# A change to a kernel

A Trainium2 kernel in Tile for eight cores. Each change is traced through the code before it is run; then its result is given, and at the end why.

## The inputs

From the reference program:

~~~python
D_MODEL = 1024
BATCH = 1
SEQ = 512
DEPTH = 2
HEAD_DIM = 128
N_MEM_TOK = 256
MEM_HEADS = 4
MEM_W = MEM_HEADS * HEAD_DIM
A_GROUPS = ((128, 1), (512, 4), (2048, 16))
N_A_GROUPS = len(A_GROUPS)
A_HEADS = 8
A_W = A_HEADS * HEAD_DIM
B_Q_HEADS = 8
B_KV_HEADS = 2
B_GROUP = B_Q_HEADS // B_KV_HEADS
B_W = B_Q_HEADS * HEAD_DIM
B_KV_W = B_KV_HEADS * HEAD_DIM
MIX_W = A_W
BRANCH_W = MIX_W + MEM_W
IN_A = 3 * N_A_GROUPS * A_W + MEM_W + BRANCH_W
IN_B = B_W + 2 * B_KV_W + MEM_W + BRANCH_W
ROPE_THETA = 500000.0
ROT_DIM_A = HEAD_DIM // 4
AXIAL_THETA = 10000.0
GRID_W = 64
Q_BLOCK = 128
EPS = 1e-6
N_A = (DEPTH + 1) // 2
N_B = DEPTH // 2
kernel_name = 'hybrid_dilated_axial_gqa_encoder'
_drawn_inputs = setup_float32
def setup_float32(seed: int = 0) -> dict:
    key = jax.random.key(0)
    ks = jax.random.split(key, 16)
    nrm = jax.random.normal
    f32 = jnp.float32
    return {
        'x': nrm(ks[0], (BATCH, SEQ, D_MODEL), f32),
        'mem': nrm(ks[1], (BATCH, N_MEM_TOK, D_MODEL), f32),
        'norm_g': 1.0 + 0.01 * nrm(ks[2], (DEPTH, D_MODEL), f32),
        'mem_norm_g': 1.0 + 0.01 * nrm(ks[3], (DEPTH, D_MODEL), f32),
        'w_mem_kv': nrm(ks[4], (DEPTH, D_MODEL, 2 * MEM_W), f32) * D_MODEL ** -0.5,
        'mem_qn_g': 1.0 + 0.01 * nrm(ks[5], (DEPTH, HEAD_DIM), f32),
        'mem_kn_g': 1.0 + 0.01 * nrm(ks[6], (DEPTH, HEAD_DIM), f32),
        'w_out': nrm(ks[7], (DEPTH, BRANCH_W, D_MODEL), f32) * BRANCH_W ** -0.5,
        'w_in_a': nrm(ks[8], (N_A, D_MODEL, IN_A), f32) * D_MODEL ** -0.5,
        'qn_a': 1.0 + 0.01 * nrm(ks[9], (N_A, N_A_GROUPS, HEAD_DIM), f32),
        'kn_a': 1.0 + 0.01 * nrm(ks[10], (N_A, N_A_GROUPS, HEAD_DIM), f32),
        'w_in_b': nrm(ks[11], (N_B, D_MODEL, IN_B), f32) * D_MODEL ** -0.5,
        'qn_b': 1.0 + 0.01 * nrm(ks[12], (N_B, HEAD_DIM), f32),
        'kn_b': 1.0 + 0.01 * nrm(ks[13], (N_B, HEAD_DIM), f32),
    }
def setup_float32(seed=0):
    import zlib
    import numpy as np
    out = dict(_drawn_inputs(seed))
    spreads = {}
    factors = {'norm_g': 8.0,
     'mem_norm_g': 8.0,
     'mem_qn_g': 8.0,
     'mem_kn_g': 8.0,
     'qn_a': 8.0,
     'kn_a': 8.0,
     'qn_b': 8.0,
     'kn_b': 8.0}
    for name, (base, spread) in spreads.items():
        noise = np.random.default_rng([zlib.crc32(name.encode()), seed]).standard_normal(out[name].shape)
        drawn = base * np.exp(spread * noise) if base else spread * noise
        out[name] = __import__('jax').numpy.asarray(drawn.astype(out[name].dtype))
    for name, factor in factors.items():
        out[name] = (out[name] * factor).astype(out[name].dtype)
    return out
def setup_inputs():
    return {k: jnp.asarray(v).astype(jnp.bfloat16) for k, v in setup_float32(0).items()}
~~~

## The kernel

This version passes the check below. Parts that the changes do not touch are left out, as marked.

~~~python
import numpy as np
import concourse.bass as bass
from concourse import mybir
BF = mybir.dt.bfloat16
F32 = mybir.dt.float32
FR = mybir.dt.float32r
FH = mybir.dt.float16
AF = mybir.ActivationFunctionType
ALU = mybir.AluOpType
AX = mybir.AxisListType
RG = [list(range(8))]
EPS = 1e-6
NEG = -1e30
QS = 128.0 ** -0.5
def input_shard_spec():
    return {}
def _bf16(a):
    import ml_dtypes
    return np.ascontiguousarray(np.asarray(a, np.float32).astype(ml_dtypes.bfloat16))
def _angles(pos, dim, theta):
    inv = theta ** (-np.arange(0, dim, 2, dtype=np.float32) / np.float32(dim))
    return pos.astype(np.float32)[:, None] * inv[None, :].astype(np.float32)
def _tables():
    S = 512
# ... lines 25 to 57 left out
def kernel(tc, ins, outs):
    nc = tc.nc
    PE, ACT, DVE, POOL, SP = nc.tensor, nc.scalar, nc.vector, nc.gpsimd, nc.sync
# ... lines 61 to 65 left out
    with tc.sbuf_pool(name="sb", bufs=1) as sb, tc.psum_pool(name="ps", bufs=1) as pp, tc.manual_schedule():
        def psum(tag, bufs, dt=F32, w=512):
            return pp.tile([128, w], dt, name=tag, tag=tag, bufs=bufs)
        onesh = sb.tile([128, 128], FH, name="onesh")
        zh = sb.tile([128, 512], FH, name="zh")
        DVE.memset(zh[:], 0.0)
        DVE.memset(onesh[:], 1.0)
        spin_ = psum("o", 1)
        def spin(n, w=512, t=None):
            t = spin_ if t is None else t
            for _ in range(n):
                PE.matmul(t[:, 0:w], onesh[:], zh[:, 0:w], start=True, stop=True, skip_group_check=True)
# ... lines 78 to 81 left out
        xt = sb.tile([128, 4, 1024], BF, name="xt", tag="xt")
        cbf = sb.tile([128, 768], BF, name="cbf")
        gv1 = sb.tile([16, 128], BF, name="gv1")
        gva = sb.tile([6, 128], BF, name="gva")
        gvb = sb.tile([22, 128], BF, name="gvb")
        c32 = sb.tile([128, 280], F32, name="c32")
        cbfm = sb.tile([128, 516], BF, name="cbfm")
        memt = sb.tile([128, 2, 1024], BF, name="memt")
        rb = sb.tile([128, 256], F32, name="rb")
        xo = sb.tile([128, 512], BF, name="xo")
        ACT.dma_start(out=cbf[:, 0:256], in_=cbfd[:, 0:256])
        ACT.dma_start(out=gv1[:], in_=ins["norm_g"].rearrange("l (j p) -> (l j) p", p=128))
        POOL.dma_start(out=gva[0:3, :], in_=ins["qn_a"][0])
        POOL.dma_start(out=gva[3:6, :], in_=ins["kn_a"][0])
# ... lines 96 to 105 left out
        def load_pair(src3, c0, c1):
            st_ = sb.tile([128, 2, 8, 128], BF, name="stg", tag="stg", bufs=3)
            SP.dma_start(out=st_[:, 0], in_=src3[:, :, bass.ds(c0, 128)])
            SP.dma_start(out=st_[:, 1], in_=src3[:, :, bass.ds(c1, 128)])
            return st_
        def cast(dst, st_, engs=(POOL, POOL)):
            for u in range(2):
                (engs[u].copy if engs[u] is ACT else engs[u].tensor_copy)(dst[:, :, u * 128:u * 128 + 128], st_[:, u])
        def load_wb(name, lo, hi, **kw):
            t = sb.tile([128, 2, 4, hi - lo], BF, name=name, **kw)
            for h in range(2):
                SP.dma_start(out=t[:, h], in_=wbd[:, h, :, lo:hi])
            return t
        wqk_ = sb.tile([128, 3, 8, 256], FR, name="wqk", tag="big")
        wqk = [wqk_[:, g] for g in range(3)]
        wv_ = sb.tile([128, 3, 8, 256], FR, name="wv3", tag="big2")
        wvg, wv23 = wv_[:, 0], wv_[:, 1]
        wmm = sb.tile([128, 8, 256], FR, name="wmm")
        wkv1 = sb.tile([128, 2, 8, 128], BF, name="wkv1")
        hm = (pid_s // 2) * 128
        own = pid_s * 128
        SP.dma_start(out=xt[:, 0, :], in_=x[0, 0:128, :])
        st0 = load_pair(wa, own, own + 3072)
        SP.dma_start(out=xt[:, 1, :], in_=x[0, 128:256, :])
        SP.dma_start(out=c32[:], in_=c32d[:, :])
# ... lines 131 to 137 left out
        kvg16 = sb.tile([128, 8, 256], FH, name="kvg16")
        yg = sb.tile([128, 8, 64], FH, name="yg")
        ymg = sb.tile([128, 8, 64], FH, name="ymg")
        KT = sb.tile([128, 2, 8, 64], FH, name="KT")
        VB = sb.tile([128, 4, 256], FH, name="VB")
        col = tc.collective(replica_groups=RG, shared_outs=[kvg16[:], yg[:], ymg[:], KT[:], VB[:]], sems=4)
        cc = col.__enter__()
        sem_kv, sem_ym, sem_y, sem_b = cc.sems
        ones32 = sb.tile([128, 2], F32, name="ones32")
        POOL.memset(ones32[:], 1.0)
        c40 = sb.tile([128, 1], F32, name="c40")
        POOL.memset(c40[:], 40.0)
        idh = sb.tile([128, 128], FH, name="idh")
        id32 = sb.tile([128, 128], F32, name="id32")
        pair_ = sb.tile([128, 2, 64], F32, name="pair")
        ident32 = id32[:]
        ng32 = sb.tile([128, 2, 8], F32, name="ng32")
        mg32 = sb.tile([128, 2, 8], F32, name="mg32")
        gg = sb.tile([128, 12], F32, name="gg")
        gbr = sb.tile([128, 448], F32, name="gbr")
        TA = sb.tile([128, 4, 3, 2, 32], F32, name="TA", tag="TA")
        TB = sb.tile([128, 4, 3, 2, 32], F32, name="TB", tag="TB")
# ... lines 160 to 164 left out
        junk = sb.tile([128, 1024], BF, name="junk")
        ss = sb.tile([128, 8], F32, name="ss")
        rr = sb.tile([128, 8], F32, name="rr")
        er = sb.tile([128, 8], F32, name="er")
        lnr = sb.tile([128, 8], F32, name="lnr")
        xgT = sb.tile([128, 8, 512], FR, name="xgT", tag="x16")
        def stats(lo, hi):
            DVE.tensor_scalar(ss[:, lo:hi], ss[:, lo:hi], 1.0 / 1024, EPS, op0=ALU.mult, op1=ALU.add)
            ACT.activation(lnr[:, lo:hi], ss[:, lo:hi], AF.Ln)
            ACT.activation(rr[:, lo:hi], lnr[:, lo:hi], AF.Exp, scale=-0.5)
            DVE.tensor_scalar(er[:, lo:hi], ss[:, lo:hi], EPS, None, op0=ALU.mult)
        def xtile(i):
            for jh in range(2):
                t = psum("S" if i % 2 else "tr", 2, BF, 1024)
                for j in range(4):
                    c = (jh * 4 + j) * 128
                    PE.transpose(t[:, j * 128:(j + 1) * 128], xt[:, i, c:c + 128], ident)
                DVE.tensor_tensor(xgT[:, jh * 4:jh * 4 + 4, i * 128:(i + 1) * 128],
                                  t[:, 0:512].rearrange("p (a b) -> p a b", a=4),
                                  ng32[:, 0, jh * 4:jh * 4 + 4].unsqueeze(2).broadcast_to([128, 4, 128]), op=ALU.mult)
        def xsq(i):
            ACT.activation(junk[:], xt[:, i, :], AF.Square, accum_out=ss[:, i:i + 1])
        qT = [sb.tile([128, 512], FR, name=f"qT{g}", tag=f"qT{g}") for g in range(3)]
        kT = [sb.tile([128, 512], FR, name=f"kT{g}", tag=f"kT{g}") for g in range(3)]
        def rstd(dst, src, eps_ap, sc=1.0 / 128):
            DVE.scalar_tensor_tensor(dst, src, sc, eps_ap, op0=ALU.mult, op1=ALU.add)
            ACT.activation(dst, dst, AF.Ln)
            ACT.activation(dst, dst, AF.Exp, scale=-0.5)
        def qk_half(g, tp, t, ps):
            i = tp * 2 + t
            for j in range(8):
                PE.matmul(ps[:, t * 256:t * 256 + 256], xgT[:, j, i * 128:(i + 1) * 128], wqk[g][:, j, :],
                          start=(j == 0), stop=(j == 7))
        def qk_mm(g, tp):
            ps = psum("pj", 3)
            for t in range(2):
                qk_half(g, tp, t, ps)
            return ps
        def qk_sq(ps):
            sq = sb.tile([128, 4], F32, name="sq", tag="sq", bufs=2)
            for u in range(4):
                ACT.activation(junk[:, 0:128], ps[:, u * 128:u * 128 + 128], AF.Square, accum_out=sq[:, u:u + 1])
            return sq
        def qk_rstd(tp, sq):
            rq = sb.tile([128, 4], F32, name="rq", tag="rq", bufs=2)
            rstd(rq[:].rearrange("p (a b) -> p a b", a=2), sq[:].rearrange("p (a b) -> p a b", a=2),
                 er[:, tp * 2:tp * 2 + 2].unsqueeze(2).broadcast_to([128, 2, 2]))
            return rq
        def qk_rope(g, tp, ps, rq):
            qk = sb.tile([128, 2, 2, 128], F32, name="qk", tag="qk", bufs=3)
            DVE.tensor_tensor(qk[:].rearrange("p a b c -> p (a b) c"), ps[:].rearrange("p (a c) -> p a c", a=4),
                              rq[:].unsqueeze(2).broadcast_to([128, 4, 128]), op=ALU.mult)
            r1 = sb.tile([128, 2, 2, 32], F32, name="r1", tag="r1", bufs=2)
            r2 = sb.tile([128, 2, 2, 32], F32, name="r2", tag="r2", bufs=2)
            DVE.tensor_tensor(r1[:], qk[:, :, :, 0:32], TA[:, tp * 2:tp * 2 + 2, g], op=ALU.mult)
            for hf in range(2):
                DVE.tensor_tensor(r2[:, :, :, 16 * hf:16 * hf + 16], qk[:, :, :, 16 - 16 * hf:32 - 16 * hf],
                                  TB[:, tp * 2:tp * 2 + 2, g, :, 16 * hf:16 * hf + 16], op=ALU.mult)
            DVE.tensor_tensor(qk[:, :, :, 0:32], r1[:], r2[:], op=ALU.add)
            return qk
        def qk_tr(g, tp, qk):
            tq = psum("tr", 2)
            for u in range(2):
                for t in range(2):
                    PE.transpose(tq[:, u * 256 + t * 128:u * 256 + t * 128 + 128], qk[:, t, u, :], ident32)
            return tq
        def qk_out(g, tp, tq):
            DVE.tensor_scalar(kT[g][:, tp * 256:tp * 256 + 256], tq[:, 256:512], gg[:, 3 + g:4 + g], None, op0=ALU.mult)
            ACT.activation(qT[g][:, tp * 256:tp * 256 + 256], tq[:, 0:256], AF.Copy, scale=gg[:, g:g + 1])
# ... lines 234 to 236 left out
        def tables(lo, hi, DVE=DVE):
            n = hi - lo
            DVE.tensor_tensor(TAv[:, :, lo:hi], cA[:, 0].unsqueeze(2).broadcast_to([128, 4, n, 32]), g6[:, lo:hi].unsqueeze(1).broadcast_to([128, 4, n, 32]), op=ALU.mult)
            for hf in range(2):
                DVE.tensor_tensor(TBv[:, :, lo:hi, 16 * hf:16 * hf + 16], cA[:, 1, :, 16 * hf:16 * hf + 16].unsqueeze(2).broadcast_to([128, 4, n, 16]),
                                  g6[:, lo:hi, 16 - 16 * hf:32 - 16 * hf].unsqueeze(1).broadcast_to([128, 4, n, 16]), op=ALU.mult)
# ... lines 243 to 288 left out
        SP.dma_start(out=cbf[:, 256:768], in_=cbfd[:, 256:768])
        SP.dma_start(out=cbfm[:], in_=cbfd[:, 768:1284])
        def step(g, tp, old):
            ps = qk_mm(g, tp)
            tq = qk_tr(*old)
            sq = qk_sq(ps)
            rq = qk_rstd(tp, sq)
            qk_out(old[0], old[1], tq)
            return qk_rope(g, tp, ps, rq)
# ... lines 298 to 300 left out
        dsel = sb.tile([128, 4, 128], F32, name="dsel", tag="dsel")
# ... lines 302 to 304 left out
        xm = sb.tile([128, 8, 256], FR, name="xm", tag="xt")
        rm = sb.tile([128, 2], F32, name="rm")
        em = sb.tile([128, 2], F32, name="em")
# ... lines 308 to 313 left out
        SP.dma_start(out=wkv1[:, 0], in_=wk1[:, :, bass.ds(hm, 128)])
        SP.dma_start(out=wkv1[:, 1], in_=wk1[:, :, bass.ds(hm + 512, 128)])
        rres = sb.tile([128, 4], F32, name="rres")
# ... lines 317 to 325 left out
        wbkv = load_wb("wbkv", 1024, 1536)
        vg = sb.tile([128, 4, 256], FH, name="vg", tag="v1")
        v23 = sb.tile([128, 4, 256], FH, name="v23")
        def v_half(i, ps, u):
            o_ = (i % 2) * 256
            for j in range(8):
                lt = xgT[:, j, i::4] if u else xgT[:, j, i * 128:(i + 1) * 128]
                PE.matmul(ps[:, o_:o_ + 256], lt, (wv23 if u else wvg)[:, j, :], start=(j == 0), stop=(j == 7))
        def va_evac(i, ps, eng):
            if eng is ACT:
                for t in range(2):
                    ACT.activation(vg[:, i + t, :], ps[:, t * 256:t * 256 + 256], AF.Copy, scale=rr[:, i + t:i + t + 1])
            else:
                DVE.tensor_tensor(vg[:, i:i + 2, :], ps[:].rearrange("p (a b) -> p a b", a=2),
                                  rr[:, i:i + 2].unsqueeze(2).broadcast_to([128, 2, 256]), op=ALU.mult)
        def vb_evac(i, ps):
            o_ = (i % 2) * 256
            ACT.activation(v23[:, i, :], ps[:, o_:o_ + 256], AF.Copy, scale=rres[:, i:i + 1])
        def sig_a(g_ap, tmp_tag, shape):
            e = sb.tile(shape, F32, name="sgm_" + tmp_tag, tag={"a": "sga", "m": "sgm"}[tmp_tag])
            DVE.tensor_scalar(e[:], g_ap, -1.0, 40.0, op0=ALU.mult, op1=ALU.min)
            return e
        def sig_b(e):
            ACT.activation(e[:], e[:], AF.Exp)
            ACT.activation(e[:], e[:], AF.Ln, bias=1.0)
            ACT.activation(e[:], e[:], AF.Exp, scale=-1.0)
        nM = sb.tile([128, 4], F32, name="nM")
        nM2 = sb.tile([128, 4, 2], F32, name="nM2")
        D = sb.tile([128, 128, 4], BF, name="D", tag="D")
        def smax(d):
            S1 = psum("S", 2)
            PE.matmul(S1[:], ident, mk1(d), start=True, stop=False)
            PE.matmul(S1[:], qT[0][:, d::4], kT[0][:], start=False, stop=True)
            DVE.tensor_reduce(nM2[:, d, 0:1], S1[:], axis=AX.X, op=ALU.max)
            S2 = psum("S", 2)
            PE.matmul(S2[:, 0:256], ident, cbf[:, 256:512], start=True, stop=False, skip_group_check=True)
            for g in (1, 2):
                PE.matmul(S2[:, (g - 1) * 128:g * 128], qT[g][:, d::4], kT[g][:, d::4], start=False, stop=True, skip_group_check=True)
            DVE.tensor_reduce(nM2[:, d, 1:2], S2[:, 0:256], axis=AX.X, op=ALU.max)
            DVE.tensor_reduce(nM[:, d:d + 1], nM2[:, d, :], axis=AX.X, op=ALU.max, negate=True)
            DVE.tensor_scalar(D[:, :, d], ident, nM[:, d:d + 1], None, op0=ALU.mult)
        gsT = sb.tile([128, 512], FH, name="gsT", tag="gsT")
        gs = sb.tile([128, 4, 128], FH, name="gs", tag="gs")
        mT0 = sb.tile([128, 8, 256], FR, name="mT0", tag="mT")
        mT1 = sb.tile([128, 8, 128], FH, name="mT1")
        k0 = sb.tile([128, 256], FR, name="k0")
        v0 = sb.tile([128, 2, 128], FH, name="v0")
        kv16 = sb.tile([128, 2, 128], FH, name="kv16")
        mraw = sb.tile([128, 2, 8, 128], BF, name="mraw", tag="PT")
        def mem_tr(i):
            for jh in range(2):
                t = psum("S", 2, BF, 1024)
                for j in range(4):
                    c = (jh * 4 + j) * 128
                    PE.transpose(t[:, j * 128:(j + 1) * 128], memt[:, i, c:c + 128], ident)
                ACT.copy(mraw[:, i, jh * 4:jh * 4 + 4, :], t[:, 0:512].rearrange("p (a b) -> p a b", a=4))
        def mem_gain(i):
            for l in ((1, 0) if i == 0 else (0,)):
                d_ = mT1[:] if l else mT0[:, :, i * 128:i * 128 + 128]
                POOL.tensor_tensor(d_, mraw[:, i], mg32[:, l, :].unsqueeze(2).broadcast_to([128, 8, 128]), op=ALU.mult)
        def mkv_mm(l, i, ps):
            for j in range(8):
                if l:
                    for u in range(2):
                        PE.matmul(ps[:, u * 128:u * 128 + 128], mT1[:, j, :], wkv1[:, u, j, :], start=(j == 0 and u == 0), stop=(j == 7), skip_group_check=True)
                else:
                    PE.matmul(ps[:, 0:256], mT0[:, j, i * 128:i * 128 + 128], wv_[:, 2, j, :], start=(j == 0), stop=(j == 7))
        def mkv_evac(l, i, ps):
            sq = sb.tile([128, 4], F32, name="sq", tag="sq", bufs=2)
            ACT.activation(junk[:, 0:128], ps[:, 0:128], AF.Square, accum_out=sq[:, 0:1])
            rq = sb.tile([128, 4], F32, name="rq", tag="rq", bufs=2)
            rstd(rq[:, 0:1], sq[:, 0:1], er[:, 4 + i:5 + i])
            km = sb.tile([128, 128], F32, name="km", tag="km", bufs=2)
            return km, lambda: DVE.tensor_scalar(km[:], ps[:, 0:128], rq[:, 0:1], None, op0=ALU.mult)
        def mkv_v(l, i, ps):
            ACT.activation(kv16[:, 1, :] if l else v0[:, i, :], ps[:, 128:256], AF.Copy, scale=rr[:, 4 + i:5 + i])
        def mkv_tr(l, i, km):
            tq = psum("tr", 2)
            PE.transpose(tq[:, 0:128], km[:], ident32)
            DVE.tensor_scalar(kv16[:, 0, :] if l else k0[:, i * 128:i * 128 + 128], tq[:, 0:128], gg[:, 8 + l:9 + l], None, op0=ALU.mult)
# ... lines 406 to 450 left out
        vb_evac(3, pb)
        pq = psum("pj", 3)
        for t in range(2):
            for j in range(8):
                PE.matmul(pq[:, t * 256:t * 256 + 256], xm[:, j, t * 128:(t + 1) * 128], wmm[:, j, :], start=(j == 0), stop=(j == 7))
        Df = D[:].rearrange("p l d -> p (l d)")
        wo0 = sb.tile([128, 12, 1024], BF, name="wo0", tag="big")
        SP.dma_start(out=wo0[:], in_=ins["w_out"][0].rearrange("(j p) c -> p j c", p=128))
        for h in range(2):
            SP.dma_start(out=rb[64 * h:64 * h + 64, :], in_=rbd[bass.ds(pid_s * 64, 64), :])
            SP.dma_start(out=xo[64 * h:64 * h + 64, :], in_=x[0, bass.ds(pid_s * 64, 64), 512 * h:512 * h + 512])
        wbq = load_wb("wbq", 0, 1024, tag="x16")
        gsm = sb.tile([128, 2, 128], FH, name="gsm")
        gsmT = sb.tile([128, 256], FH, name="gsmT")
        qmT = sb.tile([128, 256], FR, name="qmT")
        PT = sb.tile([128, 4, 512], FH, name="PT", tag="PT")
# ... lines 467 to 484 left out
        def pv_mm(i):
            lo = 64 if i == 0 else 0
            hi = 192 if i == 3 else 256
            q0 = 128 * i - 64
            for dst, a1, a2, a3 in ((dn, onesh[:], onesh[:], onesh[:]), (oT, vg[:, i, 0:128], v23[:, i, 0:128], v23[:, i, 128:256])):
                PE.matmul(dst[:, q0 + lo:q0 + hi], a1, PT[:, i, lo:hi], start=(i == 0), stop=False, skip_group_check=True)
                PE.matmul(dst[:, i::4], a2, PT[:, i, 256:384], start=False, stop=False, skip_group_check=True)
                PE.matmul(dst[:, i::4], a3, PT[:, i, 384:512], start=False, stop=(i == 3), skip_group_check=True)
# ... lines 493 to 495 left out
        sq = sb.tile([128, 4], F32, name="sq", tag="sq", bufs=2)
        for t in range(2):
            ACT.activation(junk[:, 0:128], psv[:, t, 0, :], AF.Square, accum_out=sq[:, t:t + 1])
        rq = sb.tile([128, 4], F32, name="rq", tag="rq", bufs=2)
        rstd(rq[:, 0:2], sq[:, 0:2], em[:])
        qm = sb.tile([128, 2, 128], F32, name="qm", tag="qm")
        DVE.tensor_tensor(qm[:], psv[:, :, 0, :], rq[:, 0:2].unsqueeze(2).broadcast_to([128, 2, 128]), op=ALU.mult)
        grm = sb.tile([128, 2, 128], F32, name="grm", tag="grm")
# ... lines 504 to 523 left out
        S = psum("S", 2)
        for t in range(2):
            PE.matmul(S[:, t * 256:t * 256 + 256], qmT[:, t * 128:(t + 1) * 128], k0[:], start=True, stop=True)
        nMm = sb.tile([128, 2], F32, name="nMm")
        DVE.tensor_reduce(nMm[:], S[:, 0:512].rearrange("p (t k) -> p t k", t=2), axis=AX.X, op=ALU.max, negate=True)
        Dm = sb.tile([128, 2, 128], BF, name="Dm", tag="Dm")
# ... lines 530 to 533 left out
        wbg = sb.tile([128, 2, 4, 1536], BF, name="wbg", tag="big2")
        TAB = sb.tile([128, 2, 2, 128], F32, name="TAB", tag="sga")
# ... lines 536 to 542 left out
        PTm = sb.tile([128, 512], FH, name="PTm", tag="PTm")
# ... lines 544 to 564 left out
        ytm = sb.tile([128, 256], F32, name="ytm", tag="qm")
        rdm = sb.tile([128, 256], F32, name="rdm", tag="grm")
        ym = sb.tile([128, 8, 64], FH, name="ym")
# ... lines 568 to 574 left out
        y = sb.tile([128, 512], FH, name="y")
        yt = sb.tile([128, 512], F32, name="yt", tag="dsel")
        rd = [sb.tile([128, 256], F32, name=f"rd{u}", tag=("gr", "TA")[u]) for u in range(2)]
# ... lines 578 to 582 left out
        for u in range(2):
            DVE.tensor_tensor(y[:, u * 256:u * 256 + 256], yt[:, u * 256:u * 256 + 256], rd[u][:], op=ALU.mult)
        n_y = cc.remote_dma_broadcast_einops(yg[:], y[:].rearrange("p (s t) -> p s t", s=8), remote_sem=sem_y, rearrange="R p S f -> S p R f")
        POOL.memset(wbg[:, 0, 0, 0:2], 0.0)
        SP.dma_start(out=wbg[:, 0], in_=wbd[:, 0, :, 2048:3584])
        pm1 = psum("S", 2)
        mkv_mm(1, 0, pm1)
        sspin = psum("S", 2)
        spin(4, t=sspin)
        km1, f1 = mkv_evac(1, 0, pm1)
        f1()
        mkv_v(1, 0, pm1)
        ACT.dma_start(out=wbg[:, 1], in_=wbd[:, 1, :, 2048:3584])
        spin(2, t=sspin)
        mkv_tr(1, 0, km1)
        cc.wait_inc(sem_ym, n_ym, acquire=[ymg[:]])
        yms = sb.tile([128, 4, 64], FH, name="yms")
        POOL.tensor_copy(yms[:].unsqueeze(2), ymg[:].rearrange("p (m h) t -> p m h t", h=2)[:, :, bass.ds(pid_g // 4, 1), :])
        n_kv = cc.remote_dma_broadcast_einops(kvg16[:], kv16[:].rearrange("p a b -> p (a b)"), remote_sem=sem_kv, repeat="R p f -> S p R f")
        cc.wait_inc(sem_y, n_y, acquire=[yg[:]])
        DVE.tensor_tensor(pair_[:], ident[:, 0:64].unsqueeze(1).broadcast_to([128, 2, 64]), ident[:, 64:128].unsqueeze(1).broadcast_to([128, 2, 64]), op=ALU.add)
        pair = pair_[:].rearrange("p a b -> p (a b)")
        def outproj(acc, ylist, w):
            for n_, k in enumerate([8, 9, 10, 11, 0, 1, 2, 3, 4, 5, 6, 7]):
                for h in range(2):
                    PE.matmul(acc[64 * h:64 * h + 64, :], ylist[k], w[:, k, 512 * h:512 * h + 512],
                              start=(n_ == 0), stop=(n_ == 11), skip_group_check=True)
        acc = psum("pj", 3)
        outproj(acc, [yms[:, k, :] for k in range(0)] + [yg[:, k, :] for k in range(8)] + [yms[:, k, :] for k in range(4)], wo0)
        x1 = sb.tile([128, 512], F32, name="x1")
        x1h = sb.tile([128, 512], FH, name="x1h", tag="gs")
        DVE.tensor_tensor(x1h[:], acc[:], xo[:], op=ALU.add)
        s1 = sb.tile([128, 1], F32, name="s1")
        spin(4, 256)
        th = psum("tr", 2, FH, 1024)
        for jj in range(4):
            PE.transpose(th[:, jj * 128:(jj + 1) * 128], x1h[:, jj * 128:(jj + 1) * 128], idh[:])
        ACT.activation(junk[:, 0:512], x1h[:], AF.Square, accum_out=s1[:])
        hT = sb.tile([128, 2, 4, 64], FH, name="hT")
        DVE.tensor_tensor(hT[:], th[:, 0:512].rearrange("p (j h t) -> p h j t", j=4, h=2),
                          ng32[:, 1, :].rearrange("p (h j) -> p h j", h=2).unsqueeze(3).broadcast_to([128, 2, 4, 64]), op=ALU.mult)
        spin(4, 256)
        tp_ = psum("tr", 2)
        PE.matmul(tp_[:, 0:1], pair, s1[:], start=True, stop=True)
        rs = sb.tile([128, 1], F32, name="rs")
        er1 = sb.tile([128, 1], F32, name="er1")
        DVE.tensor_scalar(rs[:], tp_[:, 0:1], 1.0 / 1024, EPS, op0=ALU.mult, op1=ALU.add)
        DVE.tensor_scalar(er1[:], rs[:], EPS, None, op0=ALU.mult)
        ACT.activation(rs[:], rs[:], AF.Ln)
        ACT.activation(rs[:], rs[:], AF.Exp, scale=-0.5)
        dg = sb.tile([64, 64], FH, name="dg")
        DVE.tensor_scalar(dg[:], ident[0:64, 0:64], rs[0:64, :], None, op0=ALU.mult)
        DVE.tensor_tensor(x1[:], acc[:], xo[:], op=ALU.add)
        def proj2(acc_ap, w, c0, c1, n):
            for k in range(8):
                for hh, c in ((0, c0), (1, c1)):
                    PE.matmul(acc_ap[64 * hh:64 * hh + 64, 0:n], hT[:, k // 4, k % 4, :], w[:, k // 4, k % 4, c:c + n],
                              start=(k == 0), stop=(k == 7), skip_group_check=True)
        def normrope(dst, src, n, p0, qk, rope):
            s = slice(p0, 128)
            sqb = sb.tile([128, 4], F32, name="sq", tag="sq", bufs=2)
            for u in range(n):
                ACT.activation(junk[s, 0:128], src[s, u * 128:u * 128 + 128], AF.Square, accum_out=sqb[s, u:u + 1])
            rqb = sb.tile([128, 4], F32, name="rq", tag="rq", bufs=2)
            def factor():
                DVE.scalar_tensor_tensor(sqb[s, 0:n], sqb[s, 0:n], 1.0 / 128, er1[s, :].broadcast_to([128 - p0, n]), op0=ALU.mult, op1=ALU.add)
                ACT.activation(rqb[s, 0:n], sqb[s, 0:n], AF.Ln)
                ACT.activation(rqb[s, 0:n], rqb[s, 0:n], AF.Exp, scale=-0.5)
            sv = src[s, 0:n * 128].rearrange("p (a c) -> p a c", a=n)
            bc = rqb[s, 0:n].unsqueeze(2).broadcast_to([128 - p0, n, 128])
            if not rope:
                factor()
                return lambda: DVE.tensor_tensor(dst[s], sv, bc, op=ALU.mult)
            ta = sb.tile([128, 4, 128], F32, name="tab", tag="qT1")
            tb = sb.tile([128, 4, 128], F32, name="tbb", tag="qT2")
            factor()
            DVE.tensor_tensor(ta[s, 0:n], sv, TAB[s, 0, qk].unsqueeze(1).broadcast_to([128 - p0, n, 128]), op=ALU.mult)
            for hf in range(2):
                DVE.tensor_tensor(tb[s, 0:n, 64 * hf:64 * hf + 64], sv[:, :, 64 - 64 * hf:128 - 64 * hf],
                                  TAB[s, 1, qk, 64 * hf:64 * hf + 64].unsqueeze(1).broadcast_to([128 - p0, n, 64]), op=ALU.mult)
            DVE.tensor_tensor(ta[s, 0:n], ta[s, 0:n], tb[s, 0:n], op=ALU.add)
            DVE.tensor_tensor(dst[s], ta[s, 0:n], bc, op=ALU.mult)
        kvp = psum("pj", 3)
        proj2(kvp, wbkv, 256, 0, 256)
        rsb = psum("tr", 2)
        PE.matmul(rsb[:, 0:64], onesh[0:64, :], dg[:], start=True, stop=True)
        vb = sb.tile([64, 256], FH, name="vb")
        kb = sb.tile([128, 2, 128], FH, name="kb")
        qp = psum("pj", 3)
        proj2(qp, wbq, 0, 512, 512)
        rsc = sb.tile([128, 64], F32, name="rsc")
        hTn = sb.tile([128, 2, 4, 64], FH, name="hTn")
        normrope(kb, kvp, 2, 64, 1, True)
        ACT.copy(rsc[:], rsb[:, 0:64])
        POOL.tensor_tensor(hTn[:].rearrange("p h j t -> p (h j) t"), hT[:].rearrange("p h j t -> p (h j) t"),
                           rsc[:].unsqueeze(1).broadcast_to([128, 8, 64]), op=ALU.mult)
        ACT.activation(vb[:], kvp[0:64, 0:256], AF.Copy, scale=rs[0:64, :])
        n_b = cc.remote_dma_broadcast_einops(VB[:], vb[:], remote_sem=sem_b, repeat="R (p j) f -> S (R p) j f", sizes={"p": 16, "j": 4})
        tk = psum("tr", 2, FH, 1024)
        for h in range(2):
            PE.transpose(tk[:, h * 64:h * 64 + 64], kb[64:128, h, :], idh[64:128, 64:128])
        kbT = sb.tile([128, 128], FH, name="kbT")
        DVE.tensor_copy(kbT[:], tk[:, 0:128])
        mp = psum("pj", 3)
        proj2(mp, wbm, 0, 256, 256)
        n_b += cc.remote_dma_broadcast_einops(KT[:], kbT[:].rearrange("p (h t) -> p h t", h=2), remote_sem=sem_b, repeat="R p h t -> S p h R t")
        qb = sb.tile([128, 4, 128], FH, name="qb", tag="v1")
        normrope(qb, qp, 4, 0, 0, True)
        wo1 = sb.tile([128, 12, 1024], BF, name="wo1", tag="big")
        ACT.dma_start(out=wo1[:], in_=ins["w_out"][1].rearrange("(j p) c -> p j c", p=128))
        gp1 = psum("S", 2)
        gp2 = psum("S", 2)
        def gates(b0, b1):
            for b in range(b0, b1):
                for k in range(8):
                    PE.matmul((gp1 if b < 8 else gp2)[:, (b % 8) * 64:(b % 8) * 64 + 64], wbg[:, k // 4, k % 4, b * 128:b * 128 + 128], hTn[:, k // 4, k % 4, :],
                              start=(k == 0), stop=(k == 7), skip_group_check=True)
        gates(0, 8)
        qmb = sb.tile([128, 2, 128], FH, name="qmb")
        qm_mul = normrope(qmb, mp, 2, 0, 0, False)
        eB = sb.tile([128, 512], F32, name="eB", tag="TB")
        eBm = sb.tile([128, 256], F32, name="eBm", tag="sgm")
        DVE.tensor_scalar(eB[:], gp1[:], -1.0, 40.0, op0=ALU.mult, op1=ALU.min)
        tk = psum("tr", 2, FH, 1024)
        for u in range(4):
            PE.transpose(tk[:, u * 128:u * 128 + 128], qb[:, u, :], idh[:])
        QT = sb.tile([128, 2, 4, 64], FH, name="QT", tag="gsT")
        DVE.tensor_copy(QT[:], tk[:, 0:512].rearrange("p (u h t) -> p h u t", u=4, h=2))
        QTf = QT[:].rearrange("p h u t -> p h (u t)")
        qm_mul()
        for a_ in (dict(), dict(bias=1.0), dict(scale=-1.0)):
            ACT.activation(eB[:], eB[:], AF.Ln if a_.get("bias") else AF.Exp, **a_)
        tk = psum("tr", 2, FH, 1024)
        for u in range(2):
            PE.transpose(tk[:, u * 128:u * 128 + 128], qmb[:, u, :], idh[:])
        QmT = sb.tile([128, 2, 2, 64], FH, name="QmT")
        ACT.activation(QmT[:], tk[:, 0:256].rearrange("p (u h t) -> p h u t", u=2, h=2), AF.Copy, scale=gg[:, 7:8])
        cc.wait_inc(sem_b, n_b, acquire=[KT[:], VB[:]])
        cc.wait_inc(sem_kv, n_kv, acquire=[kvg16[:]])
        col.__exit__(None, None, None)
        xa = sb.tile([128, 2, 8, 256], BF, name="xa", tag="xt")
        col = tc.collective(replica_groups=RG, shared_outs=[xa[:]], sems=2)
        cc = col.__enter__()
        sem_x = cc.sems
        nMq = [sb.tile([128, 2], F32, name=f"nMq{h}") for h in range(2)]
        Dq = [sb.tile([128, 2, 128], BF, name=f"Dq{h}", tag=("D", "Dq1")[h]) for h in range(2)]
        k1v = kvg16[:].rearrange("p (m s) (a e) -> p m s a e", s=2, a=2)
        for h in range(2):
            for t in range(2):
                Sq = psum("pj", 3)
                PE.matmul(Sq[:], QT[:, h, t * 2:t * 2 + 2, :].rearrange("p a b -> p (a b)"),
                          KT[:, h].rearrange("p r t -> p (r t)"), start=True, stop=True)
                DVE.tensor_reduce(nMq[h][:, t:t + 1], Sq[:], axis=AX.X, op=ALU.max, negate=True)
                if h + t == 1:
                    gates(8 + 2 * h, 10 + 2 * h)
            DVE.tensor_tensor(Dq[h][:], ident.unsqueeze(1).broadcast_to([128, 2, 128]), nMq[h][:].unsqueeze(2).broadcast_to([128, 2, 128]), op=ALU.mult)
        ACT.activation(eBm[:], gp2[:, 0:256], AF.Relu, bias=c40[:, 0:1])
        ACT.activation(eBm[:], eBm[:], AF.Exp, scale=-1.0, bias=c40[:, 0:1])
        ACT.activation(eBm[:], eBm[:], AF.Ln, bias=1.0)
        ACT.activation(eBm[:], eBm[:], AF.Exp, scale=-1.0)
        Sm = [psum("tr", 2) for _ in range(2)]
        nMb = sb.tile([128, 2], F32, name="nMb")
        Db = sb.tile([128, 2, 128], BF, name="Db", tag="Dm")
        gsB = sb.tile([128, 768], FH, name="gsB")
        PB = [sb.tile([128, 4, 256], FH, name=f"PB{h}", tag=f"kT{h}") for h in range(2)]
        PTb = sb.tile([128, 512], FH, name="PTb", tag="PTm")
        def stb(h, jp):
            st = psum("pj", 3)
            PE.matmul(st[:].rearrange("p (a b) -> p a b", a=2), ones, Dq[h][:].rearrange("p t q -> p (t q)").unsqueeze(1).broadcast_to([128, 2, 256]),
                      start=True, stop=False, skip_group_check=True)
            for a in range(2):
                PE.matmul(st[:, a * 256:a * 256 + 256], KT[:, h].rearrange("p r t -> p (r t)")[:, jp * 2 + a::4], QTf[:, h, :], start=False, stop=True, skip_group_check=True)
            ACT.activation(PB[h][:, jp * 2:jp * 2 + 2, :].rearrange("p a b -> p (a b)"), st[:], AF.Exp)
        def pvb(h, j):
            PE.matmul(ob[h][:, 256:512], onesh[:], PB[h][:, j, :], start=(j == 0), stop=(j == 3), skip_group_check=True)
            PE.matmul(ob[h][:, 0:256], VB[:, j, h * 128:h * 128 + 128], PB[h][:, j, :], start=False, stop=(j == 3), skip_group_check=True)
        yBh = [sb.tile([128, 4, 64], FH, name=f"yB{h}", tag=f"yB{h}") for h in range(3)]
        yt2 = [sb.tile([128, 256], F32, name=f"yt2{h}", tag=("dsel", "gr")[h]) for h in range(2)]
        rd2 = [sb.tile([128, 256], F32, name=f"rd2{h}", tag=("kT2", "qT0")[h]) for h in range(2)]
        def ychain(h):
            ACT.activation(rd2[h][:], ob[h][:, 256:512], AF.Ln)
            ACT.activation(rd2[h][:], rd2[h][:], AF.Exp, scale=-1.0)
            DVE.tensor_tensor(yt2[h][:], ob[h][:, 0:256], gsB[:, h * 256:h * 256 + 256], op=ALU.mult)
            DVE.tensor_tensor(yBh[h][:].rearrange("p a b -> p (a b)"), yt2[h][:], rd2[h][:], op=ALU.mult)
# ... lines 767 to 802 left out
        ytb = sb.tile([128, 256], F32, name="ytb", tag="qm")
        rdb = sb.tile([128, 256], F32, name="rdb", tag="grm")
# ... lines 805 to 808 left out
        x2 = sb.tile([128, 2, 256], BF, name="x2")
        ov = out[0].rearrange("(r t) (h u f) -> t h u r f", r=8, h=2, u=2)
        ns = []
        accs = [psum("pj", 3) for _ in range(2)]
        def outb(u, ks):
            for k in ks:
                for h in range(2):
                    PE.matmul(accs[u][64 * h:64 * h + 64, 0:256], yBh[k // 4][:, k % 4, :], wo1[:, k, 512 * h + 256 * u:512 * h + 256 * u + 256],
                              start=(k == 0), stop=(k == 11), skip_group_check=True)
        for u in range(2):
            outb(u, range(4))
        outb(0, range(4, 8))
        for u in range(2):
            outb(u, range(8 - 4 * u, 12))
            acc = accs[u]
            DVE.tensor_tensor(x2[:, u], acc[:, 0:256], x1[:, 256 * u:256 * u + 256], op=ALU.add)
            ns.append(cc.remote_dma_broadcast_einops(xa[:, u], x2[:, u], remote_sem=sem_x[u], repeat="R p f -> S p R f"))
        for u in range(2):
            cc.wait_inc(sem_x[u], ns[u], acquire=[xa[:, u]])
            SP.dma_start(out=ov[:, 0, u], in_=xa[0:64, u])
            ACT.dma_start(out=ov[:, 1, u], in_=xa[64:128, u])
        col.__exit__(None, None, None)
~~~

## The check

Each version is built for the chip and then run in the instruction-level simulator with its race detector on. The run must end, and the outputs must be finite and agree with the reference within bounds. A version can fail by a data race, a semaphore race, a deadlock, NaN or inf, wrong values, a read of memory that it has not written, or a refusal by the build. The simulator fills memory that was never written with NaN and refuses most reads of bytes that still belong to an earlier tile. Tile gives a tile its slot at its first write; tiles of one tag take their slots in the order in which the code first writes them, while other ready work may be reordered; a deadlock over slots is found when the kernel is built.

## Change 1, to the kernel above

~~~diff
--- before.py
+++ after.py
@@ -116,8 +116,12 @@
             for h in range(2):
                 SP.dma_start(out=t[:, h], in_=wbd[:, h, :, lo:hi])
             return t
-        wqk_ = sb.tile([128, 3, 8, 256], FR, name="wqk", tag="big")
-        wqk = [wqk_[:, g] for g in range(3)]
+        wqk = [sb.tile([128, 8, 256], FR, name=f"wqk{g}", tag=f"big{g}") for g in range(3)]
+        def load_wo(l, eng):
+            w = [sb.tile([128, 4, 1024], BF, name=f"wo{l}{g}", tag=f"big{g}") for g in range(3)]
+            for g in range(3):
+                eng.dma_start(out=w[g][:], in_=ins["w_out"][l].rearrange("(j p) c -> p j c", p=128)[:, 4 * g:4 * g + 4])
+            return w
         wv_ = sb.tile([128, 3, 8, 256], FR, name="wv3", tag="big2")
         wvg, wv23 = wv_[:, 0], wv_[:, 1]
         wmm = sb.tile([128, 8, 256], FR, name="wmm")
@@ -454,8 +458,7 @@
             for j in range(8):
                 PE.matmul(pq[:, t * 256:t * 256 + 256], xm[:, j, t * 128:(t + 1) * 128], wmm[:, j, :], start=(j == 0), stop=(j == 7))
         Df = D[:].rearrange("p l d -> p (l d)")
-        wo0 = sb.tile([128, 12, 1024], BF, name="wo0", tag="big")
-        SP.dma_start(out=wo0[:], in_=ins["w_out"][0].rearrange("(j p) c -> p j c", p=128))
+        wo0 = load_wo(0, SP)
         for h in range(2):
             SP.dma_start(out=rb[64 * h:64 * h + 64, :], in_=rbd[bass.ds(pid_s * 64, 64), :])
             SP.dma_start(out=xo[64 * h:64 * h + 64, :], in_=x[0, bass.ds(pid_s * 64, 64), 512 * h:512 * h + 512])
@@ -587,7 +590,7 @@
         SP.dma_start(out=wbg[:, 0], in_=wbd[:, 0, :, 2048:3584])
         pm1 = psum("S", 2)
         mkv_mm(1, 0, pm1)
-        sspin = psum("S", 2)
+        sspin = psum("pj", 3)
         spin(4, t=sspin)
         km1, f1 = mkv_evac(1, 0, pm1)
         f1()
@@ -598,32 +601,54 @@
         cc.wait_inc(sem_ym, n_ym, acquire=[ymg[:]])
         yms = sb.tile([128, 4, 64], FH, name="yms")
         POOL.tensor_copy(yms[:].unsqueeze(2), ymg[:].rearrange("p (m h) t -> p m h t", h=2)[:, :, bass.ds(pid_g // 4, 1), :])
-        n_kv = cc.remote_dma_broadcast_einops(kvg16[:], kv16[:].rearrange("p a b -> p (a b)"), remote_sem=sem_kv, repeat="R p f -> S p R f")
         cc.wait_inc(sem_y, n_y, acquire=[yg[:]])
         DVE.tensor_tensor(pair_[:], ident[:, 0:64].unsqueeze(1).broadcast_to([128, 2, 64]), ident[:, 64:128].unsqueeze(1).broadcast_to([128, 2, 64]), op=ALU.add)
         pair = pair_[:].rearrange("p a b -> p (a b)")
-        def outproj(acc, ylist, w):
-            for n_, k in enumerate([8, 9, 10, 11, 0, 1, 2, 3, 4, 5, 6, 7]):
+        ylist = [yg[:, k, :] for k in range(8)] + [yms[:, k, :] for k in range(4)]
+        KO = [8, 9, 10, 11, 0, 1, 2, 3, 4, 5, 6, 7]
+        def outa(u, ks):
+            for k in ks:
                 for h in range(2):
-                    PE.matmul(acc[64 * h:64 * h + 64, :], ylist[k], w[:, k, 512 * h:512 * h + 512],
-                              start=(n_ == 0), stop=(n_ == 11), skip_group_check=True)
-        acc = psum("pj", 3)
-        outproj(acc, [yms[:, k, :] for k in range(0)] + [yg[:, k, :] for k in range(8)] + [yms[:, k, :] for k in range(4)], wo0)
+                    c = 512 * h + 256 * u
+                    PE.matmul(acca[u][64 * h:64 * h + 64, 0:256], ylist[k], wo0[k // 4][:, k % 4, c:c + 256],
+                              start=(k == 8), stop=(k == 7), skip_group_check=True)
         x1 = sb.tile([128, 512], F32, name="x1")
-        x1h = sb.tile([128, 512], FH, name="x1h", tag="gs")
-        DVE.tensor_tensor(x1h[:], acc[:], xo[:], op=ALU.add)
-        s1 = sb.tile([128, 1], F32, name="s1")
-        spin(4, 256)
-        th = psum("tr", 2, FH, 1024)
-        for jj in range(4):
-            PE.transpose(th[:, jj * 128:(jj + 1) * 128], x1h[:, jj * 128:(jj + 1) * 128], idh[:])
-        ACT.activation(junk[:, 0:512], x1h[:], AF.Square, accum_out=s1[:])
-        hT = sb.tile([128, 2, 4, 64], FH, name="hT")
-        DVE.tensor_tensor(hT[:], th[:, 0:512].rearrange("p (j h t) -> p h j t", j=4, h=2),
-                          ng32[:, 1, :].rearrange("p (h j) -> p h j", h=2).unsqueeze(3).broadcast_to([128, 2, 4, 64]), op=ALU.mult)
-        spin(4, 256)
+        x1h = [sb.tile([128, 256], FH, name=f"x1h{u}", tag=("gs", "gsT")[u]) for u in range(2)]
+        hT = [sb.tile([128, 2, 2, 64], FH, name=f"hT{u}") for u in range(2)]
+        s1 = [sb.tile([128, 1], F32, name=f"s1{u}") for u in range(2)]
+        def x1_evac(u):
+            DVE.tensor_tensor(x1h[u][:], acca[u][:, 0:256], xo[:, 256 * u:256 * u + 256], op=ALU.add)
+            ACT.activation(junk[:, 0:256], x1h[u][:], AF.Square, accum_out=s1[u][:])
+        def x1_tr(u):
+            th = psum("tr", 2, FH, 1024)
+            for jj in range(2):
+                PE.transpose(th[:, jj * 128:(jj + 1) * 128], x1h[u][:, jj * 128:(jj + 1) * 128], idh[:])
+            DVE.tensor_tensor(hT[u][:], th[:, 0:256].rearrange("p (j h t) -> p h j t", j=2, h=2),
+                              ng32[:, 1, :].rearrange("p (h j) -> p h j", h=2)[:, :, 2 * u:2 * u + 2].unsqueeze(3).broadcast_to([128, 2, 2, 64]), op=ALU.mult)
+        def hTk(k):
+            return hT[(k % 4) // 2][:, k // 4, k % 2, :]
+        def proj2(acc_ap, w, c0, c1, n, us=(0, 1)):
+            for u in us:
+                for k in (2 * u, 2 * u + 1, 4 + 2 * u, 5 + 2 * u):
+                    for hh, c in ((0, c0), (1, c1)):
+                        PE.matmul(acc_ap[64 * hh:64 * hh + 64, 0:n], hTk(k), w[:, k // 4, k % 4, c:c + n],
+                                  start=(k == 0), stop=(k == 7), skip_group_check=True)
+        acca = [psum("S", 2) for _ in range(2)]
+        outa(0, KO)
+        x1_evac(0)
+        outa(1, KO[:8])
+        x1_tr(0)
+        outa(1, KO[8:])
+        x1_evac(1)
+        kvp = psum("pj", 3)
+        proj2(kvp, wbkv, 256, 0, 256, (0,))
+        x1_tr(1)
+        qps = [psum("pj", 3) for _ in range(2)]
+        proj2(qps[0], wbq, 0, 512, 256, (0,))
         tp_ = psum("tr", 2)
-        PE.matmul(tp_[:, 0:1], pair, s1[:], start=True, stop=True)
+        for u in range(2):
+            PE.matmul(tp_[:, 0:1], pair, s1[u][:], start=(u == 0), stop=(u == 1))
+        proj2(kvp, wbkv, 256, 0, 256, (1,))
         rs = sb.tile([128, 1], F32, name="rs")
         er1 = sb.tile([128, 1], F32, name="er1")
         DVE.tensor_scalar(rs[:], tp_[:, 0:1], 1.0 / 1024, EPS, op0=ALU.mult, op1=ALU.add)
@@ -632,12 +657,6 @@
         ACT.activation(rs[:], rs[:], AF.Exp, scale=-0.5)
         dg = sb.tile([64, 64], FH, name="dg")
         DVE.tensor_scalar(dg[:], ident[0:64, 0:64], rs[0:64, :], None, op0=ALU.mult)
-        DVE.tensor_tensor(x1[:], acc[:], xo[:], op=ALU.add)
-        def proj2(acc_ap, w, c0, c1, n):
-            for k in range(8):
-                for hh, c in ((0, c0), (1, c1)):
-                    PE.matmul(acc_ap[64 * hh:64 * hh + 64, 0:n], hT[:, k // 4, k % 4, :], w[:, k // 4, k % 4, c:c + n],
-                              start=(k == 0), stop=(k == 7), skip_group_check=True)
         def normrope(dst, src, n, p0, qk, rope):
             s = slice(p0, 128)
             sqb = sb.tile([128, 4], F32, name="sq", tag="sq", bufs=2)
@@ -653,8 +672,8 @@
             if not rope:
                 factor()
                 return lambda: DVE.tensor_tensor(dst[s], sv, bc, op=ALU.mult)
-            ta = sb.tile([128, 4, 128], F32, name="tab", tag="qT1")
-            tb = sb.tile([128, 4, 128], F32, name="tbb", tag="qT2")
+            ta = sb.tile([128, 2, 128], F32, name="tab", tag="qT1")
+            tb = sb.tile([128, 2, 128], F32, name="tbb", tag="qT2")
             factor()
             DVE.tensor_tensor(ta[s, 0:n], sv, TAB[s, 0, qk].unsqueeze(1).broadcast_to([128 - p0, n, 128]), op=ALU.mult)
             for hf in range(2):
@@ -662,20 +681,20 @@
                                   TAB[s, 1, qk, 64 * hf:64 * hf + 64].unsqueeze(1).broadcast_to([128 - p0, n, 64]), op=ALU.mult)
             DVE.tensor_tensor(ta[s, 0:n], ta[s, 0:n], tb[s, 0:n], op=ALU.add)
             DVE.tensor_tensor(dst[s], ta[s, 0:n], bc, op=ALU.mult)
-        kvp = psum("pj", 3)
-        proj2(kvp, wbkv, 256, 0, 256)
+        proj2(qps[0], wbq, 0, 512, 256, (1,))
         rsb = psum("tr", 2)
         PE.matmul(rsb[:, 0:64], onesh[0:64, :], dg[:], start=True, stop=True)
         vb = sb.tile([64, 256], FH, name="vb")
         kb = sb.tile([128, 2, 128], FH, name="kb")
-        qp = psum("pj", 3)
-        proj2(qp, wbq, 0, 512, 512)
+        proj2(qps[1], wbq, 256, 768, 256)
         rsc = sb.tile([128, 64], F32, name="rsc")
         hTn = sb.tile([128, 2, 4, 64], FH, name="hTn")
         normrope(kb, kvp, 2, 64, 1, True)
+        for u in range(2):
+            DVE.tensor_tensor(x1[:, 256 * u:256 * u + 256], acca[u][:, 0:256], xo[:, 256 * u:256 * u + 256], op=ALU.add)
         ACT.copy(rsc[:], rsb[:, 0:64])
-        POOL.tensor_tensor(hTn[:].rearrange("p h j t -> p (h j) t"), hT[:].rearrange("p h j t -> p (h j) t"),
-                           rsc[:].unsqueeze(1).broadcast_to([128, 8, 64]), op=ALU.mult)
+        for u in range(2):
+            POOL.tensor_tensor(hTn[:, :, 2 * u:2 * u + 2, :], hT[u][:], rsc[:].unsqueeze(1).unsqueeze(1).broadcast_to([128, 2, 2, 64]), op=ALU.mult)
         ACT.activation(vb[:], kvp[0:64, 0:256], AF.Copy, scale=rs[0:64, :])
         n_b = cc.remote_dma_broadcast_einops(VB[:], vb[:], remote_sem=sem_b, repeat="R (p j) f -> S (R p) j f", sizes={"p": 16, "j": 4})
         tk = psum("tr", 2, FH, 1024)
@@ -686,10 +705,11 @@
         mp = psum("pj", 3)
         proj2(mp, wbm, 0, 256, 256)
         n_b += cc.remote_dma_broadcast_einops(KT[:], kbT[:].rearrange("p (h t) -> p h t", h=2), remote_sem=sem_b, repeat="R p h t -> S p h R t")
-        qb = sb.tile([128, 4, 128], FH, name="qb", tag="v1")
-        normrope(qb, qp, 4, 0, 0, True)
-        wo1 = sb.tile([128, 12, 1024], BF, name="wo1", tag="big")
-        ACT.dma_start(out=wo1[:], in_=ins["w_out"][1].rearrange("(j p) c -> p j c", p=128))
+        n_kv = cc.remote_dma_broadcast_einops(kvg16[:], kv16[:].rearrange("p a b -> p (a b)"), remote_sem=sem_kv, repeat="R p f -> S p R f")
+        qb = [sb.tile([128, 2, 128], FH, name=f"qb{p_}", tag=("v1", "dsel")[p_]) for p_ in range(2)]
+        for p_ in range(2):
+            normrope(qb[p_], qps[p_], 2, 0, 0, True)
+        wo1 = load_wo(1, ACT)
         gp1 = psum("S", 2)
         gp2 = psum("S", 2)
         def gates(b0, b1):
@@ -697,26 +717,23 @@
                 for k in range(8):
                     PE.matmul((gp1 if b < 8 else gp2)[:, (b % 8) * 64:(b % 8) * 64 + 64], wbg[:, k // 4, k % 4, b * 128:b * 128 + 128], hTn[:, k // 4, k % 4, :],
                               start=(k == 0), stop=(k == 7), skip_group_check=True)
-        gates(0, 8)
         qmb = sb.tile([128, 2, 128], FH, name="qmb")
         qm_mul = normrope(qmb, mp, 2, 0, 0, False)
-        eB = sb.tile([128, 512], F32, name="eB", tag="TB")
-        eBm = sb.tile([128, 256], F32, name="eBm", tag="sgm")
-        DVE.tensor_scalar(eB[:], gp1[:], -1.0, 40.0, op0=ALU.mult, op1=ALU.min)
         tk = psum("tr", 2, FH, 1024)
-        for u in range(4):
-            PE.transpose(tk[:, u * 128:u * 128 + 128], qb[:, u, :], idh[:])
         QT = sb.tile([128, 2, 4, 64], FH, name="QT", tag="gsT")
+        for p_ in range(2):
+            gates(4 * p_, 4 * p_ + 4)
+            for u in range(2):
+                PE.transpose(tk[:, (p_ * 2 + u) * 128:(p_ * 2 + u) * 128 + 128], qb[p_][:, u, :], idh[:])
         DVE.tensor_copy(QT[:], tk[:, 0:512].rearrange("p (u h t) -> p h u t", u=4, h=2))
         QTf = QT[:].rearrange("p h u t -> p h (u t)")
         qm_mul()
-        for a_ in (dict(), dict(bias=1.0), dict(scale=-1.0)):
-            ACT.activation(eB[:], eB[:], AF.Ln if a_.get("bias") else AF.Exp, **a_)
-        tk = psum("tr", 2, FH, 1024)
-        for u in range(2):
-            PE.transpose(tk[:, u * 128:u * 128 + 128], qmb[:, u, :], idh[:])
+        tkm = psum("tr", 2, FH, 1024)
         QmT = sb.tile([128, 2, 2, 64], FH, name="QmT")
-        ACT.activation(QmT[:], tk[:, 0:256].rearrange("p (u h t) -> p h u t", u=2, h=2), AF.Copy, scale=gg[:, 7:8])
+        eB = sb.tile([128, 512], F32, name="eB", tag="TB")
+        eBm = sb.tile([128, 256], F32, name="eBm", tag="sgm")
+        ACT.activation(eB[:], gp1[:], AF.Relu, bias=c40[:, 0:1])
+        ACT.activation(eB[:], eB[:], AF.Exp, scale=-1.0, bias=c40[:, 0:1])
         cc.wait_inc(sem_b, n_b, acquire=[KT[:], VB[:]])
         cc.wait_inc(sem_kv, n_kv, acquire=[kvg16[:]])
         col.__exit__(None, None, None)
@@ -733,6 +750,12 @@
                 PE.matmul(Sq[:], QT[:, h, t * 2:t * 2 + 2, :].rearrange("p a b -> p (a b)"),
                           KT[:, h].rearrange("p r t -> p (r t)"), start=True, stop=True)
                 DVE.tensor_reduce(nMq[h][:, t:t + 1], Sq[:], axis=AX.X, op=ALU.max, negate=True)
+                if h + t == 0:
+                    for u in range(2):
+                        PE.transpose(tkm[:, u * 128:u * 128 + 128], qmb[:, u, :], idh[:])
+                    ACT.activation(QmT[:], tkm[:, 0:256].rearrange("p (u h t) -> p h u t", u=2, h=2), AF.Copy, scale=gg[:, 7:8])
+                    ACT.activation(eB[:], eB[:], AF.Ln, bias=1.0)
+                    ACT.activation(eB[:], eB[:], AF.Exp, scale=-1.0)
                 if h + t == 1:
                     gates(8 + 2 * h, 10 + 2 * h)
             DVE.tensor_tensor(Dq[h][:], ident.unsqueeze(1).broadcast_to([128, 2, 128]), nMq[h][:].unsqueeze(2).broadcast_to([128, 2, 128]), op=ALU.mult)
@@ -813,7 +836,7 @@
         def outb(u, ks):
             for k in ks:
                 for h in range(2):
-                    PE.matmul(accs[u][64 * h:64 * h + 64, 0:256], yBh[k // 4][:, k % 4, :], wo1[:, k, 512 * h + 256 * u:512 * h + 256 * u + 256],
+                    PE.matmul(accs[u][64 * h:64 * h + 64, 0:256], yBh[k // 4][:, k % 4, :], wo1[k // 4][:, k % 4, 512 * h + 256 * u:512 * h + 256 * u + 256],
                               start=(k == 0), stop=(k == 11), skip_group_check=True)
         for u in range(2):
             outb(u, range(4))
~~~

### Trace

1. The diff, in order.
 - `wqk_` (tag big) becomes three `wqk{g}` tiles on big0 to big2. `load_wo` loads each w_out layer as three tiles on those tags.
 - `wo0` comes from `load_wo(0, SP)`.
 - `sspin` moves from PSUM tag S to pj.
 - The `n_kv` broadcast moves below the KT broadcast.
 - `outproj` becomes `outa` over `acca[0..1]` (tag S). `x1h`, `hT`, `s1` split in two, `proj2` gains `us`, two spins go.
 - The `x1` adds move below `normrope(kb)`.
 - `tab`/`tbb` shrink to two heads; `qp` becomes `qps`, `qb` two tiles (v1, dsel).
 - `gates(0, 8)` is split. The eB chain uses Relu with `c40`; the qmb transposes and the end of eB move into the Sq loop.
 - `outb` indexes `wo1[k // 4][:, k % 4, ...]`.

2. Weight tiles. One `wqk` tile is 8·256·4 = 8192 bytes, one wo tile 4·1024·2 = 8192, and three make the old 24 KiB. `wqk[g][:, j, :]` indexes a tile where it indexed an AP. The rearranged weight sliced `4 * g:4 * g + 4` gives j = 0..3, 4..7, 8..11. For k = 0, 6, 11 the reads are (0,0), (1,2), (2,3), which match. Each tag is written in the order wqk, wo0, wo1. wo1's loads stand on ACT after every `outa` matmul, so they wait only on earlier PE work. The casts into wqk are in left-out lines.

3. `outa` by hand. KO starts at 8 and ends at 7, so `start=(k == 8)` and `stop=(k == 7)` bracket each group. For u=1, `KO[:8]` is 8..11, 0..3 and `KO[8:]` is 4..7: one start, one stop, with transposes into another bank between. Halves h write partitions 0–63 and 64–127. Does the start for h=1 clear the bits of h=0? The Trainium skill's PSUM page puts the clearing at bank × written quadrants, so the halves are separate. Columns 512h+256u agree with `xo[:, 256*u:...]`.

4. Split transpose. Block jj of half u holds features 512h + 128(2u+jj) + p, so j = 2u+jj. The gain slice `[:, :, 2 * u:2 * u + 2]` is that j range, shape [128,2,2,64] on both inputs. `hTk(6)`: (6%4)//2 = 1, h = 1, j index 0, hence j = 2. `hTk(1)`: hT[0], h 0, j 1. Correct.

5. `proj2` order is 0,1,4,5 then 2,3,6,7. Start at k=0 comes first, stop at k=7 last. For kvp the parts straddle `x1_tr(1)`, the qps[0] half and the `tp_` matmuls, all in other banks. Do the u=0 parts read hT[1] before it exists? They touch k = 0,1,4,5 only, all hT[0]. `tp_` sums s1[0] and s1[1] in one start/stop pair, equal to the old 512-wide sum.

6. PSUM slots, S (2). pm1's readers (`mkv_evac`, `f1`, `mkv_v`) come before acca, which then holds both slots until the moved `x1` adds. gp1's first write, `gates(0, 4)`, waits for those adds. They need acca and xo and follow `normrope(kb)` on DVE, which needs kvp, and kvp's matmuls precede the gates. No cycle.

7. pj (3): sspin ends before kvp, qps[0], qps[1] take slots. mp is the fourth, and its first write waits for kvp's readers. `normrope(kb)` and the vb copy are ahead of it; the kb transposes on PE need them already. Sq then takes qps[0]'s slot, freed by `normrope(qb[0])`, whose DVE work stands before the reduces.

8. tr (2): th0, th1, tp_, rsb, tk, tk, tkm, Sm. tp_ waits for hT[0]'s multiply, rsb for hT[1]'s, the kb tk for the rs read, the QT tk for the `rsc` copy, tkm for `kbT`. Each reader comes before the write. Could Sm overtake tkm, since tkm is only written inside the loop at h+t == 0? Sm is first written after the loop, so tag order holds and QmT's read frees the slot.

9. SBUF tags. gsT: gsT, x1h1, QT. x1h1 is read by PE and ACT before QT's copy. dsel: dsel, yt, qb1, yt2[0]; yt is consumed by y, qb1 by the transposes before `ychain`. gs gets x1h0, v1 gets qb0. Growth is one extra small s1 tile. All rope calls now have n=2, so `ta[s, 0:n]` fits [128,2,128].

10. Head split: qps[0] takes columns 0–255 and 512–767, qps[1] 256–511 and 768–1023, so `p_*2+u` runs over the old four heads per half. tk columns 0–511 are all written before the QT copy.

11. hTn: two POOL multiplies fill j 0–1 and 2–3. Both operands are SBUF, so the ban on GpSimd touching PSUM is respected; `rsc` comes through `ACT.copy` from rsb. `gates` reads hTn whole, after both.

12. eB: Relu(x+40), then exp(40 − that), equals exp(min(−x, 40)), the old value within fp32 rounding. Ln(1+·) and exp(−·) follow in the loop at h=0, t=0. `c40` is a POOL memset far above. Is eB consumed half done? Its consumers lie in left-out lines after the loop, behind both steps. qmb is written by `qm_mul()` before the moved transposes. gp1's eight groups restart the bank's bits at each block, but each is finished before the next, and clearing leaves data.

13. Semaphores: `n_kv` is set before `cc.wait_inc(sem_kv, n_kv, ...)`; sem_kv has no other printed user. kv16 was finished by `mkv_v(1, ...)` and `mkv_tr(1, ...)`. The KT and VB increments still make up one n_b. The wait precedes `col.__exit__`, and kvg16 is read after it.

14. Weighing. No printed line yields a failure. The riskiest new access is the late `x1` read of acca while gp1 and gp2 want those banks; the slot wait on those DVE adds, with no path back from them to the gates, closes it. What remains is unseen lines that might name `wqk_` or order slots differently. The forecast is a pass.

Verdict before the run: it passes the check (chance of passing: 86 in 100).

### Result

The version deadlocked.

~~~text
concourse.bass_interp.DeadlockException: Deadlock detected!
Tile wv3_137 (needed by I-406, InstTensorCopy from kernel.py::113) is waiting for a slot of tag 'big2' of pool 'sb' (bufs=1); all of that tag's slots are held by wqk2_136.
Tile stg_524 (needed by I-525, InstDMACopy from kernel.py::108) is waiting for a slot of tag 'stg' (without tag= or offset=, a tile's tag is its name) of pool 'sb' (bufs=3); all of that tag's slots are held by stg_321, stg_355, stg_454.
If the tiles on a line above must be live at the same time, raise bufs= for their tag or give some of them another tag.
Core 0, ins I-407, InstTensorCopy from kernel.py::113 deadlocked waiting for instruction I-406, InstTensorCopy from kernel.py::113 to start in instruction I-407
Core 0, ins I-409, InstTensorTensor from kernel.py::306 deadlocked waiting for instruction I-407, InstTensorCopy from kernel.py::113 to start in instruction I-409
Core 0, ins I-457, InstTensorCopy from kernel.py::314 deadlocked waiting for instruction I-409, InstTensorTensor from kernel.py::306 to start in instruction I-457
Core 0, ins I-458, InstTensorCopy from kernel.py::315 deadlocked waiting for instruction I-457, InstTensorCopy from kernel.py::314 to start in instruction I-458
Core 0, ins I-459, InstTensorCopy from kernel.py::316 deadlocked waiting for instruction I-458, InstTensorCopy from kernel.py::315 to start in instruction I-459
Core 0, ins I-460, InstTensorCopy from kernel.py::113 deadlocked waiting for instruction I-459, InstTensorCopy from kernel.py::316 to start in instruction I-460
Core 0, ins I-461, InstTensorCopy from kernel.py::113 deadlocked waiting for instruction I-460, InstTensorCopy from kernel.py::113 to start in instruction I-461
Core 0, ins I-507, InstMatmult from kernel.py::325 deadlocked waiting for instruction I-409, InstTensorTensor from kernel.py::306 to complete in instruction I-507
[cut]
~~~

## Trying a fix

The message's first tile line says that wv3_137, needed by the cast copy I-406, waits for tag big2 with bufs=1, held by wqk2_136. Change 1 writes tag=f"big{g}" for g in range(3), so g=2 makes big2, which `wv_` and `wbg` already use. Per its own lines, I-407 waits for I-406, I-409 for I-407, and matmul I-507 for I-409. The projections read `wqk[2]` while `wv_` must be live too, so the slot likely cannot free behind those queues. The stg line, with stg_524 behind three held tiles, likely shows loads queued behind stalled casts. The message is cut. A repair must give wqk and wo a tag family of their own. Renaming both new f-strings, `wqk` and `load_wo`, keeps their sharing and leaves existing users alone.

~~~diff
--- before.py
+++ after.py
@@ -117,7 +117,7 @@
                 SP.dma_start(out=t[:, h], in_=wbd[:, h, :, lo:hi])
             return t
-        wqk = [sb.tile([128, 8, 256], FR, name=f"wqk{g}", tag=f"big{g}") for g in range(3)]
+        wqk = [sb.tile([128, 8, 256], FR, name=f"wqk{g}", tag=f"wslot{g}") for g in range(3)]
         def load_wo(l, eng):
-            w = [sb.tile([128, 4, 1024], BF, name=f"wo{l}{g}", tag=f"big{g}") for g in range(3)]
+            w = [sb.tile([128, 4, 1024], BF, name=f"wo{l}{g}", tag=f"wslot{g}") for g in range(3)]
             for g in range(3):
                 eng.dma_start(out=w[g][:], in_=ins["w_out"][l].rearrange("(j p) c -> p j c", p=128)[:, 4 * g:4 * g + 4])
~~~

`wv_` and `wbg` get big2 back to themselves, so the cast no longer waits for `wqk[2]`. The three wslot tags take 3·8192 = 24576 bytes per partition and big2 another 24576, the same total as the old big and big2. Each wslot runs wqk, wo0, wo1. What remains is a second fault in the reordered PSUM work or in left-out lines, hidden so far by the early deadlock; the printed slot orders show no cycle, so a pass is likely. Chance of passing: 86 in 100.

The patched version passed the check.

The pass confirms the cause and cures it for the check; the patched version was not run on a chip. The split tiles and their handover stay, nothing is given up, and no order is added. "A repair must give wqk and wo a tag family of their own" is too strong: the message also offers raising `bufs=` for the tag, which was not tried. How `wqk2` stayed held, and the `stg` line, rest partly on left-out lines.

## Why change 1 failed

The rule that decides the case comes from the message and from Tile's tag rule: tiles of one tag share its `bufs` slots, whatever their names or shapes, and a later tile gets the slot only once the earlier one is released. In the first kernel `wqk_` had the tag `big`, distinct from `big2`, so the query/key weights and `wv_` could be live together.

On a chip. The build stops while the instructions are being ordered, so no program exists and nothing reaches a chip.

The trace in hindsight. Step 2 went wrong. It claimed "Each tag is written in the order wqk, wo0, wo1" and checked only the sharers that the diff creates; on `big2` the order is `wqk2`, `wv3`, `wo02`, `wbg`, `wo12`. Its next claim, that wo1's loads wait only on earlier PE work, is false for the same reason: `wo12` follows `wbg`, and the `gates` matmuls that read `wbg` are written after those loads. Step 1 had already listed "tiles on big0 to big2", yet no step set `big2` against the existing tags. One clash, `tag="big2"` on `wv3`, is a context line directly below `load_wo` in the same hunk.

Step 2's 8192 bytes and 24 KiB were right, but equal size says nothing about who shares a slot. Step 9, on SBUF tags, looked at gsT, dsel, gs and v1 and left out big0 to big2. Its count of growth missed that, as written, big0 and big1 were the only new slots for three tiles. Step 14 then said that no printed line yields a failure, which the two `big2` lines contradict, and ranked the late `x1` read of acca as the riskiest new access. A smaller slip, without effect here, is in step 7: the kb transposes need `normrope(kb)` but not the vb copy, which writes `vb`, a tile that they do not read.

To carry over. When a change builds pool tags from an f-string, expand every value and search the whole kernel for each resulting string; a match in the same pool makes the tiles share that tag's `bufs` slots, so check that enough of the earlier tiles can be released before each later one is first written.
